# A change to a kernel

A Trainium2 kernel in raw Bass. Each change is traced through the code before it is run; then its result is given, and at the end why.

## The inputs

From the reference program:

~~~python
D_MODEL = 1024
BATCH = 1
SEQ = 512
DEPTH = 1
DEC_BATCH = 1
DEC_SEQ = 32
PAST_LEN = 128
CHUNK = 64
N_HEADS = D_MODEL // 128
HEAD_DIM = 64
V_DIM = 2 * HEAD_DIM
QK_WIDTH = N_HEADS * 2 * HEAD_DIM
V_WIDTH = N_HEADS * V_DIM
ROT_DIM = HEAD_DIM // 4
ROPE_THETA = 500000.0
ATTN_SCALE = HEAD_DIM ** -0.5
Q_BLOCK = 128
POOL_WINDOWS = (2, 4, 8, 16)
N_POOL_GROUPS = 4
POOL_WIDTH = D_MODEL // 2
POOL_GROUP_DIM = POOL_WIDTH // N_POOL_GROUPS
POOL_BUF = max(POOL_WINDOWS) - 1
N_EXPERT_GROUPS = 4
EXPERTS_PER_GROUP = 4
N_EXPERTS = N_EXPERT_GROUPS * EXPERTS_PER_GROUP
EXPERT_TOP_K = 2
EXPERT_HIDDEN = D_MODEL // 2
IN_WIDTH = POOL_WIDTH + 2 * QK_WIDTH + V_WIDTH + 2 * D_MODEL
IN_SPLITS = (POOL_WIDTH, POOL_WIDTH + QK_WIDTH, POOL_WIDTH + 2 * QK_WIDTH, POOL_WIDTH + 2 * QK_WIDTH + V_WIDTH)
RMS_EPS = 1e-6
kernel_name = 'hybrid_pool_diffattn_hiermoe_stream_step'
~~~

The reference program's inputs, by name, type and shape:

~~~text
x_prompt: float32 [1, 512, 1024]
x_sample: float32 [1, 32, 1024]
cache_k: float32 [1, 1, 128, 8, 128]
cache_v: float32 [1, 1, 128, 8, 128]
state_pool: float32 [1, 1, 15, 512]
norm_mix_g: float32 [1, 1024]
w_in: float32 [1, 1024, 5632]
b_gate: float32 [1, 2048]
lambda_q1: float32 [1, 64]
lambda_k1: float32 [1, 64]
lambda_q2: float32 [1, 64]
lambda_k2: float32 [1, 64]
subln_g: float32 [1, 128]
pool_w: float32 [1, 4, 128, 128]
pool_scale: float32 [1, 512]
w_pool_branch: float32 [1, 512, 1024]
w_attn_branch: float32 [1, 1024, 1024]
w_out: float32 [1, 1024, 1024]
norm_ffn_g: float32 [1, 1024]
w_router_group: float32 [1, 1024, 4]
b_router_group: float32 [1, 4]
w_router_expert: float32 [1, 4, 1024, 4]
b_router_expert: float32 [1, 4, 4]
w_expert_gate: float32 [1, 16, 1024, 512]
w_expert_up: float32 [1, 16, 1024, 512]
w_expert_down: float32 [1, 16, 512, 1024]
final_norm_g: float32 [1024]
~~~

## The kernel

This version passes the check below. Parts that the changes do not touch are left out, as marked.

~~~python
import math
from contextlib import ExitStack
import concourse.bass as bass
import numpy as np
from concourse import mybir
F32 = mybir.dt.float32
F32R = mybir.dt.float32r
I32 = mybir.dt.int32
ALU = mybir.AluOpType
ACT = mybir.ActivationFunctionType
AX = mybir.AxisListType
P = 128
D = 1024
KD = D // P
SEQ, DEC, PAST = 512, 32, 128
TOK = SEQ + DEC
HALF = TOK // 2
NT = 5
LAST = P - DEC
HEADS, HD, CHUNK = 8, 64, 64
POOLW, NG, GD, BUF = 512, 4, 128, 15
WINDOWS = (2, 4, 8, 16)
EPS = 1e-6
SCALE = HD ** -0.5
LAM_INIT = 0.8 - 0.6 * math.exp(-0.3 * 0)
ROT, THETA = 16, 500000.0
EXPERTS, EG, EPG, HID = 16, 4, 4, 512
Q0, GATE0 = POOLW, POOLW + 3 * D
NEG = -1e30
CLAMP, BIG_SCALE, BIG_SUM = 1.5e18, 2.0 ** -70, 2.0 ** 116
TILES_PER_EXPERT = -(-TOK // P)
# ... lines 32 to 35 left out
SLOT = 1024
RA, S, RM = 4, 4, 24
C_ID, C_COS, C_SIN, C_INV, C_TRI, C_ONE = 0, 128, 288, 448, 508, 636
C_NEGH, C_NEGA, C_IOTA, C_VAL, C_LIST, C_STEP, C_TILE, C_NONE, C_EPS, C_SLOT, C_W = (
    764, 892, 1020, 1036, 1041, 1051, 1055, 1060, 1061, 1062, 1190)
def constants():
    c = np.zeros((P, C_W), np.float32)
    c[:, C_ID:C_ID + P] = np.eye(P)
    pos = np.arange(NT * P).reshape(NT, P)
    pos[4] = np.concatenate([np.arange(SEQ - LAST, SEQ), PAST + np.arange(DEC)])
# ... lines 46 to 70 left out
def build(nc, a, o):
    base0 = nc.sbuf_base
    base0 = (base0 + 63) // 64 * 64
    K = 1024
    ends = [0]
    def at(name, off, shape, dt=F32):
        n = int(np.prod(shape[1:])) * 4
        ends[0] = max(ends[0], off + n)
        return nc.alloc_sbuf_tensor_at(name, shape, dt, offset=base0 + off)
    def region(off):
        pos = [off]
# ... lines 82 to 85 left out
        take.pos = pos
        return take
    with ExitStack() as ctx:
        sem = lambda n: ctx.enter_context(nc.semaphore(n))
        wh = at("wh", 0, [P, S, SLOT], F32R)
        wl = at("wl", 16 * K, [P, S, SLOT], F32R)
# ... lines 92 to 94 left out
        bg = small("bg", [P, 16])
# ... lines 96 to 99 left out
        nlam = small("nlam", [P, 1])
        rsx = small("rsx", [P, NT])
        mx = small("mx", [P, 2, 2])
        nb = small("nb", [P, 2, 2])
        esum = small("esum", [P, 2, 2])
        rinv = small("rinv", [P, 2, 2])
        ssa = small("ssa", [P, NT, HEADS])
        rsa = small("rsa", [P, NT, HEADS])
        ssb = small("ssb", [P, NT, HEADS])
# ... lines 109 to 119 left out
        HR = 60 * K + 384
        hr = region(HR)
        qkv = hr("qkv", [P, NT, 384])
        E = hr("E", [P, 2, 2, 512])
        Am = hr("Am", [P, 512])
# ... lines 125 to 131 left out
        ath = hr("ath", [P, 4, P], F32R)
        atl = hr("atl", [P, 4, P], F32R)
# ... lines 134 to 136 left out
        xn = r0("xn", [P, 2, D])
        r1 = region(HR)
        dd = r1("dd", [P, NG, TOK])
# ... lines 140 to 146 stand in the diff
        rsq = at("rsq", r2.pos[0], [P, D])
        gt = r2("gt", [P, 2, TOK])
        assert r2.pos[0] <= 99 * K
        r3 = region(HR)
# ... lines 151 to 157 stand in the diff
        hl = r3("hl", [P, 4, P], F32R)
        yb = r3("yb", [P, 2, D])
        oht = r3("oht", [P, 2, NT, EXPERTS])
        assert r3.pos[0] <= 99 * K, r3.pos[0]
        att = at("att", 99 * K, [P, NT, HEADS, P])
        r4 = region(100 * K + 512)
        plh = r4("plh", [P, NG, TOK], F32R)
        pll = r4("pll", [P, NG, TOK], F32R)
        hTh = at("hTh", 119 * K, [P, KD, TOK], F32R)
        hTl = at("hTl", 136 * K, [P, KD, TOK], F32R)
# ... lines 168 to 174 stand in the diff
        h2T = r5("h2T", [P, KD, P])
# ... lines 176 to 181 stand in the diff
        lv = r5("lv", [P, ROWS])
        lw = r5("lw", [P, ROWS])
        rt = r5("rt", [P, 16, NT])
        assert r5.pos[0] <= 203 * K, r5.pos[0]
# ... lines 186 to 192 stand in the diff
        gb = at("gb", 203 * K, [P, D])
        rot = at("rot", 203 * K, [P, 4, 160])
        asq = at("asq", 203 * K + 2560, [P, 2, P])
        bsq = at("bsq", 203 * K + 3584, [P, P])
# ... lines 197 to 199 left out
        ps = ctx.enter_context(nc.psum_tensor("ps", [P, 8, 512], F32))
# ... lines 201 to 203 left out
        raw_in = [sem(f"raw_in{i}") for i in range(RA)]
        raw_h = [sem(f"raw_head{i}") for i in range(RA)]
        hi_done, lo_done, mm_done = sem("hi_done"), sem("lo_done"), sem("mm_done")
# ... lines 207 to 210 left out
        last_mm, ws_act, ws_dve, pool_done, dh_done, dl_done = (sem(n) for n in (
            "last_mm", "ws_act", "ws_dve", "pool_done", "pool_hi", "pool_lo"))
        out_done, lam_s, lam_e, lam_done = sem("out_done"), sem("lam_sums"), sem("lam_exp"), sem("lam_done")
        acc_mm, acc_ev, rope_done, vhi_done, vlo_done, ckv_in, kv_out = (sem(n) for n in (
            "acc_mm", "acc_ev", "rope_done", "vhi_done", "vlo_done", "ckv_in", "kv_out"))
        tr_mm, tr_hi, tr_lo, sc_mm, nb_done, exp_done, am_done, ta_mm, ath_done, atl_done, av_mm, av_ev = (
            sem(n) for n in ("tr_mm", "tr_hi", "tr_lo", "sc_mm", "nb_done", "exp_done", "am_done", "ta_mm",
                             "ath_done", "atl_done", "av_mm", "av_ev"))
        an_done, at_mm, at_hi, at_lo = sem("an_done"), sem("at_mm"), sem("at_hi"), sem("at_lo")
        ab_sum, ab_hi, ab_lo, o_mm, o_ev = (sem(n) for n in (
            "ab_sum", "ab_hi", "ab_lo", "o_mm", "o_ev"))
# ... lines 222 to 227 stand in the diff
            "m_hi", "m_lo", "m_mm", "pool_chain", "pool_go", "xg_mm", "xg_hi", "xg_lo"))
        si_done, hid_done, hid_mm, hid_hi, hid_lo, y_ev = (sem(n) for n in (
            "silu_done", "hid_done", "hid_mm", "hid_hi", "hid_lo", "y_ev"))
        g_in = [sem(f"gather_in{i}") for i in range(2)]
        y_out = [sem(f"y_out{i}") for i in range(2)]
        Y0 = (3 * 16, 2 * 16)
        fy_in = [sem(f"fy_in{i}") for i in range(NT)]
        f_out, f_sum, f_rt, f_done = (sem(n) for n in ("f_out", "f_sum", "f_root", "f_done"))
        s_sum, s_rt, s_done, s_ch = (sem(n) for n in ("sample_sum", "sample_root", "sample_done", "sample_chain"))
        s_inv = sem("sample_inverse")
        id_m = cst[:, C_ID:C_ID + P]
        col = lambda t: slice(P * t, P * t + P) if t < 4 else slice(TOK - P, TOK)
        w_in = a["w_in"][0]
        def columns(w, c0, rows0, rows=4):
            return w[rows0 * P:(rows0 + rows) * P, c0:c0 + 256].rearrange("(k p) n -> p k n", p=P)
        ws, jobs = [], []
        def job(stage, i, views):
            jobs.append((stage, i, list(range(len(ws), len(ws) + len(views)))))
            ws.extend(views)
# ... lines 247 to 272 stand in the diff
            m, q = divmod(n - O0, 4)
            return a["w_out"][0][2 * P * q:2 * P * (q + 1), 512 * m:512 * (m + 1)].rearrange("(k p) n -> p k n", p=P)
        def head_source(h, k):
# ... lines 276 to 282 stand in the diff
        new_k, new_v = o["new_k_prompt"][0, 0], o["new_v_prompt"][0, 0]
# ... lines 284 to 292 left out
        def _(sp):
# ... lines 294 to 351 left out
            def head_out(g):
                sp.wait_ge(rope_done, g + 1)
                sp.sem_inc(sp_go, 1)
                for j, (dp, ds) in enumerate(((new_k, new_ks), (new_v, new_vs))):
                    c = slice(P * (j + 1), P * (j + 2))
                    sp.dma_start(dp[:, g, :].rearrange("(t p) c -> p t c", p=P), qkv[:, 0:4, c]).then_inc(kv_out, 16)
                    sp.dma_start(ds[:, g, :], qkv[LAST:P, 4, c]).then_inc(kv_out, 16)
            for q in range(4):
                load_head(H0 + 4 + q, 1, q)
            with sp.Fori(1, HEADS - 1) as h:
                head_loads(h)
# ... lines 363 to 369 stand in the diff
            sp.dma_start(gb[:], a["norm_ffn_g"][0].partition_broadcast(P)).then_inc(gb_in, 16)
# ... lines 371 to 409 left out
            with sp.If(more > 0):
                with sp.Fori(1, TILES_PER_EXPERT) as j:
                    with sp.Fori(0, EXPERTS // 2) as eh:
# ... lines 413 to 415 left out
                        nxt = sp.snap((2 * eh + 2) % EXPERTS)
# ... lines 417 to 499 left out
            nc.gpsimd.tensor_tensor(ob[r, 4, :], ob[r, 4, :], gb[r], ALU.mult).then_inc(s_done, 1)
# ... lines 501 to 507 stand in the diff
                if n >= O0 + S:
                    act.wait_ge(at_mm, NT)
                    if n >= O0 + S + 2:
                        act.wait_ge(mm_done, O0)
                elif n >= S:
                    act.wait_ge(mm_done, n - S + 1)
                w = words(n)
                nc.scalar.activation(split_slot(n)[0][:, 0:w], rawA[:, n % RA, 0:w], ACT.Copy).then_inc(hi_done, 1)
            split = [0]
            def split_to(n):
                while split[0] <= n:
                    hi(split[0])
                    split[0] += 1
            def root(rows, t, scratch, done):
# ... lines 522 to 524 left out
                nc.scalar.activation(rsx[rows, t:t + 1], rsx[rows, t:t + 1], ACT.Sqrt, scale=1.0 / D,
                                     bias=cst[rows, C_EPS:C_EPS + 1]).then_inc(done, 1)
# ... lines 527 to 532 left out
            for t in range(NT):
                act.wait_ge(xt_mm, t + 1)
                b, n0, c0 = 2 * (t % 4), P if t < 4 else DEC, P * t
# ... lines 536 to 546 left out
            for j, (stage, i, chunks) in enumerate(jobs):
# ... lines 548 to 550 left out
                acc = ps[:, b:b + 4, 0:HALF].rearrange("p (c h) n -> p c h n", c=2)
# ... lines 552 to 555 left out
                else:
                    act.wait_ge(mm_done, chunks[-1] + 1)
                if stage == "u":
                    n1 = SEQ - HALF
# ... lines 560 to 569 stand in the diff
                        nc.scalar.activation(ddh[:], dd[:], ACT.Copy).then_inc(dh_done, 1)
                elif stage == "last":
                    nc.scalar.activation(pst[96:P, :, :], ps[96:P, b:b + 2, :], ACT.Copy).then_inc(ws_act, 1)
                elif stage == "pl":
                    for c in range(2):
# ... lines 575 to 587 stand in the diff
                if w == WH:
# ... lines 589 to 591 left out
                act.wait_ge(mm_done, n - S + 1)
                nc.scalar.activation(wh[:, sl, 0:w], rawA[:, sl, 0:w], ACT.Copy).then_inc(hi_done, 1)
            def evacuate(h):
                for t in range(NT):
                    if t < 4:
                        act.wait_ge(acc_mm, 4 * h + t + 1)
                    else:
                        act.wait_ge(mm_done, H0 + 4 * h + 4)
                    if t == 0 and not (isinstance(h, int) and h == 0):
                        act.wait_ge(kv_out, 64 * h)
# ... lines 602 to 608 stand in the diff
                act.wait_ge(ckv_in, 32 * (g + 1))
                nc.scalar.activation(vh[:, 0:NT, :], qkv[:, :, 2 * P:3 * P], ACT.Copy)
                nc.scalar.activation(vh[:, NT, :], ckv[:, 1, :], ACT.Copy).then_inc(vhi_done, 1)
                nxt(3)
                act.wait_ge(tr_mm, 2 * g + 1)
                nc.scalar.activation(qkh[:, :, 0:SEQ], ps[:, 5:7, :], ACT.Copy).then_inc(tr_hi, 1)
                act.wait_ge(tr_mm, 2 * g + 2)
                v = ps[:, 7, 0:2 * P].rearrange("p (m n) -> p m n", m=2)
# ... lines 617 to 669 stand in the diff
                nc.scalar.activation(mh[:, 2 * m:2 * m + 2, :], mA[:, 2 * m:2 * m + 2, :], ACT.Copy).then_inc(ab_hi, 1)
            split_to(NCH - 1)
            for t in range(NT):
# ... lines 673 to 677 left out
                else:
                    act.wait_ge(lo_done, NCH)
# ... lines 680 to 747 left out
        def _(dve):
            V = nc.vector
            links = [0]
            def link(ins, base=0):
                links[0] += 1
                ins.then_inc(dch, 1)
                dve.wait_ge(dch, base + links[0])
# ... lines 755 to 760 left out
            split = [0]
            def split_to(n):
                while split[0] <= n:
                    lo(split[0])
                    split[0] += 1
# ... lines 766 to 768 left out
            def rows_lo(t):
                b, n0, c0 = 2 * (t % 4), P if t < 4 else DEC, P * t
# ... lines 771 to 788 left out
            for i in range(2):
                ins = V.scalar_tensor_tensor(out=lamv[:, 2 * i, :], in0=lamv[:, 2 * i, :], scalar=1.0,
                                             in1=lamv[:, 2 * i + 1, :], op0=ALU.mult, op1=ALU.mult,
                                             accum_out=lame[:, i:i + 1])
# ... lines 793 to 820 left out
            split_to(6)
            for j, (stage, i, chunks) in enumerate(jobs):
                b = 4 * (j % 2)
# ... lines 824 to 830 stand in the diff
                    dve.wait_ge(dh_done, 1)
                    V.tensor_tensor(ddl[:], dd[:], ddh[:].bitcast(F32), ALU.subtract).then_inc(dl_done, 1)
                if stage == "pl":
                    dve.wait_ge(ws_act, count(act_jobs, j))
                    for c in range(2):
                        g = 2 * i + c
                        ins = V.scalar_tensor_tensor(out=pll[:, g, :].rearrange("p (h n) -> p h n", h=2), in0=acc[:, c],
                                                     scalar=psc[:, g:g + 1],
                                                     in1=plh[:, g, :].bitcast(F32).rearrange("p (h n) -> p h n", h=2),
                                                     op0=ALU.mult, op1=ALU.subtract)
                    ins.then_inc(ws_dve, 1)
                if stage == "pA":
# ... lines 843 to 859 stand in the diff
                sin = cst[:, C_SIN:C_SIN + 160].rearrange("p (t g d) -> p t g d", t=NT, g=4)
                tmp = [rot[:, r, :].rearrange("p (t g d) -> p t g d", t=NT, g=4) for r in range(4)]
                dve.wait_ge(acc_ev, NT * (g + 1))
                V.tensor_tensor(tmp[0], x1, cos, ALU.mult)
                V.tensor_tensor(tmp[1], x2, sin, ALU.mult)
                V.tensor_tensor(tmp[2], x2, cos, ALU.mult)
# ... lines 866 to 871 stand in the diff
                nxt(3)
                dve.wait_ge(tr_hi, 3 * g + 1)
                V.tensor_tensor(qkl[:, :, 0:SEQ], ps[:, 5:7, :], qkh[:, :, 0:SEQ].bitcast(F32), ALU.subtract).then_inc(tr_lo, 1)
                dve.wait_ge(tr_hi, 3 * g + 3)
                w = ps[:, 7, 0:2 * P].rearrange("p (m n) -> p m n", m=2)
                V.tensor_tensor(qkl[:, :, SEQ:TOK], w[:, :, LAST:P], qkh[:, :, SEQ:TOK].bitcast(F32),
# ... lines 878 to 930 stand in the diff
            link(V.tensor_tensor(isb[:], isb[:], fin[:], ALU.mult))
            link(V.tensor_scalar(rsa[:], ssa[:], 2.0 ** -40 / P, 2.0 ** -40 * EPS, ALU.mult, ALU.add))
# ... lines 933 to 935 left out
            V.tensor_scalar(fin[:], ssb[:], one, 2.0 ** -20, ALU.is_lt, ALU.mult).then_inc(ms_done, 1)
# ... lines 937 to 939 left out
            for t in range(NT + 1):
# ... lines 941 to 943 left out
                if t:
                    dve.wait_ge(at_hi, t)
                    v, oh, ol = rows_lo(t - 1)
                    V.scalar_tensor_tensor(out=ol, in0=v, scalar=sbg[:, 0:1], in1=oh, op0=ALU.mult,
                                           op1=ALU.subtract).then_inc(at_lo, 1)
            for m in range(4):
                b = 4 * (m % 2)
                acc = ps[:, b:b + 4, 0:HALF].rearrange("p (c h) n -> p c h n", c=2)
# ... lines 952 to 958 stand in the diff
                                mh[:, 2 * m:2 * m + 2, :].bitcast(F32), ALU.subtract).then_inc(ab_lo, 1)
            split_to(NCH - 1)
            dve.wait_ge(gb_in, 32)
            for t in range(NT):
# ... lines 963 to 968 left out
                if t >= 2:
                    dve.wait_ge(y_out[t % 2], 16 * (t // 2))
# ... lines 971 to 976 stand in the diff
                                 rb[:].unsqueeze(1).broadcast_to([P, NT, 20]), ALU.add))
            iota = cst[:, C_IOTA:C_IOTA + EXPERTS].unsqueeze(1).broadcast_to([P, NT, EXPERTS])
# ... lines 979 to 990 left out
            first_max(ra[1][:], EXPERTS, m1, chosen[:, 0], ra[3][:])
            link(V.scalar_tensor_tensor(out=ra[2][:], in0=chosen[:, 0], scalar=2 * NEG, in1=ra[1][:], op0=ALU.mult, op1=ALU.add))
# ... lines 993 to 998 stand in the diff
            row = lambda c, n: cst[:, c:c + n].unsqueeze(1).unsqueeze(1).broadcast_to([P, 2, NT, n])
            values = cst[:, C_LIST:C_LIST + 2 * NT].rearrange("p (k t) -> p k t", k=2)
            link(V.tensor_tensor(oht[:], chosen[:], kt(values, EXPERTS), ALU.mult))
            dve.wait_ge(pos_mm, 1)
            pos = ps[:, 7, 0:NT * EXPERTS].rearrange("p (t e) -> p t e", t=NT).unsqueeze(1).broadcast_to([P, 2, NT, EXPERTS])
# ... lines 1004 to 1090 left out
        def _(pe):
            T = nc.tensor
            def three(out, sh, sl, mh_, ml_, start, stop, **kw):
                T.matmul(out, sh, mh_, start=start, stop=False, **kw)
                T.matmul(out, sh, ml_, start=False, stop=False, **kw)
                return T.matmul(out, sl, mh_, start=False, stop=stop, **kw)
# ... lines 1097 to 1112 left out
            def stationary(chunk_ids, banks, rhs_h, rhs_l, k_first, k_last):
                k = k_first
                for n in chunk_ids:
# ... lines 1116 to 1125 left out
                    ins.then_inc(mm_done, 1)
                return ins
            for j, (stage, i, chunks) in enumerate(jobs):
                b = 4 * (j % 2)
                if j >= 2:
# ... lines 1131 to 1137 stand in the diff
                elif stage == "last":
                    for k, c1 in enumerate((BUF + SEQ, UW)):
# ... lines 1140 to 1142 left out
                else:
                    pe.wait_ge(lo_done, chunks[0] + 1)
# ... lines 1145 to 1154 left out
            def project(h, j):
                n = H0 + 4 * h + j // 2
                sl, k = (H0 + j // 2) % S, j % 2
                if k == 0:
                    pe.wait_ge(lo_done, n + 1)
                wc = slice(384 * k, 384 * k + 384)
                for t in range(NT):
                    if j == 0:
                        if isinstance(h, int) and h == 0:
                            if t == 0:
                                pe.wait_ge(ws_act, len(act_jobs))
                                pe.wait_ge(ws_dve, len(dve_jobs))
                        else:
                            pe.wait_ge(acc_ev, NT * (h - 1) + t + 1)
                    ins = three(ps[:, t, 0:384], hTh[:, j, col(t)], hTl[:, j, col(t)], wh[:, sl, wc], wl[:, sl, wc],
                                j == 0, j == KD - 1)
                    if j == KD - 1 and t < 4:
                        ins.then_inc(acc_mm, 1)
                if k == 1:
                    ins.then_inc(mm_done, 1)
# ... lines 1175 to 1215 left out
            def values(g, t):
# ... lines 1217 to 1221 left out
                ins.then_inc(av_mm, 1)
            def attend_step(g, s):
                if s >= 2:
                    values(g, s - 2)
                if s < NT:
                    scores(g, s)
                if 1 <= s <= NT:
                    turn_probs(g, s - 1)
# ... lines 1230 to 1253 stand in the diff
                    pe.wait_ge(av_ev, NT * HEADS)
# ... lines 1255 to 1294 left out
            for t in (NT - 2, NT - 1):
                turn_rows(t)
# ... lines 1297 to 1307 stand in the diff
                    ins = T.matmul(ps[:, 4, 0:ROWS], slot_hot[:, k, t, :],
                                   item_hot[:, k, t].rearrange("p j e -> p (j e)"), start=(k == t == 0), stop=(k == 1 and t == NT - 1))
# ... lines 1310 to 1392 left out
~~~

## The check

Each version is built for the chip and then run in the instruction-level simulator with its race detector on. The run must end, and the outputs must be finite and agree with the reference within bounds. A version can fail by a data race, a semaphore race, a deadlock, NaN or inf, wrong values, a read of memory that it has not written, or a refusal by the build. The simulator fills memory that was never written with NaN and refuses most reads of bytes that still belong to an earlier tile.

## Change 1, to the kernel above

~~~diff
--- before.py
+++ after.py
@@ -140,7 +140,6 @@
         ddh = r1("ddh", [P, NG, TOK], F32R)
         ddl = r1("ddl", [P, NG, TOK], F32R)
         B1 = r1("B1", [P, NG, UW])
-        sg = r1("sg", [P, 2, TOK])
         r2 = region(HR)
         mh = r2("mh", [P, KD, TOK], F32R)
         ml = r2("ml", [P, KD, TOK], F32R)
@@ -151,7 +150,7 @@
         xg = r3("xg", [P, 2, D])
         xh = r3("xh", [P, KD, P], F32R)
         xl = r3("xl", [P, KD, P], F32R)
-        slot_hot = at("slot_hot", r3.pos[0], [P, 2, NT, P])
+        slot_hot = at("slot_hot", r3.pos[0], [P, 2, NT, P], F32R)
         hid = r3("hid", [P, HID])
         hsl = r3("hsl", [P, HID])
         hh = r3("hh", [P, 4, P], F32R)
@@ -168,7 +167,7 @@
         mA = at("mA", 153 * K, [P, KD, TOK])
         U = at("U", 153 * K, [P, NG, UW])
         B2 = at("B2", 162 * K, [P, NG - 1, UW])
-        gB = at("gB", 170 * K, [P, KD, TOK])
+        gate = at("gate", 170 * K, [P, KD, TOK])
         rawA = at("rawA", 187 * K, [P, RA, SLOT])
         rawM = at("rawM", 99 * K, [P, RM, SLOT])
         r5 = region(195 * K)
@@ -176,6 +175,7 @@
         lg = r5("lg", [P, NT, EG + EXPERTS])
         ra = [r5(f"ra{i}", [P, NT, EXPERTS]) for i in range(4)]
         chosen = r5("chosen", [P, 2, NT, EXPERTS])
+        cum = r5("cum", [P, NT + 1, EXPERTS])
         pk = r5("pk", [P, 2, NT])
         pj = r5("pj", [P, 2, NT])
         ge = r5("ge", [P, 2, NT, TILES_PER_EXPERT])
@@ -186,7 +186,7 @@
         woh = [at(f"woh{i}", o * K, [P, 2, SLOT], F32R) for i, o in enumerate((99, 119))]
         wol = [at(f"wol{i}", o * K, [P, 2, SLOT], F32R) for i, o in enumerate((107, 127))]
         hb = at("hb", 187 * K, [P, 2, D])
-        item_hot = at("item_hot", 195 * K, [P, 2, NT, TILES_PER_EXPERT, EXPERTS])
+        item_hot = at("item_hot", 195 * K, [P, 2, NT, TILES_PER_EXPERT, EXPERTS], F32R)
         fy = at("fy", 99 * K, [P, NT, 2, D])
         ob = at("ob", 139 * K, [P, NT, D])
         fsq = at("fsq", 159 * K, [P, 2, D])
@@ -222,6 +222,7 @@
         gb_in, h2_done, h2_mm, h2_ev, lg_mm, gd_done, ge_done, sel_done, pos_mm, hot_done, ls_mm, id_done, xg_clear = (
             sem(n) for n in ("gain_in", "h2_done", "h2_mm", "h2_ev", "lg_mm", "gd_done", "ge_done",
                              "sel_done", "pos_mm", "hot_done", "list_mm", "id_done", "xg_clear"))
+        cum_done, gb_mm, gb_ev, gate_done = sem("cum_done"), sem("gate_mm"), sem("gate_ev"), sem("gate_done")
         sp_go = sem("sp_go")
         m_raw = [sem(f"m_raw{i}") for i in range(RM)]
         m_hi, m_lo, m_mm, p_ch, p_go, xg_mm, xg_hi, xg_lo = (sem(n) for n in (
@@ -247,26 +248,30 @@
         for i in range(2):
             job("u", i, [columns(w_in, 256 * i, 4 * q) for q in range(2)])
         for i in range(4):
-            job("gB", i, [columns(w_in, GATE0 + D + 256 * i, 4 * q) for q in range(2)])
+            job("gA", i, [columns(w_in, GATE0 + 256 * i, 4 * q) for q in range(2)])
         jobs.append(("last", 0, []))
         job("pl", 0, [a["pool_w"][0].rearrange("g c e -> c g e")])
         jobs.append(("pl", 1, [len(ws) - 1]))
         for i in range(4):
-            job("gA", i, [columns(w_in, GATE0 + 256 * i, 4 * q) for q in range(2)])
             job("pA", i, [columns(a["w_pool_branch"][0], 256 * i, 0)])
         H0 = len(ws)
-        AB0 = H0 + 4 * HEADS
+        GB0 = H0 + 4 * HEADS
+        AB0 = GB0 + 8
         O0 = AB0 + 8
         NCH = O0 + 8
         act_jobs = [j for j, (s, _, _) in enumerate(jobs) if s != "pA"]
         dve_jobs = [j for j, (s, _, _) in enumerate(jobs) if s in ("pl", "pA")]
         count = lambda js, j: sum(1 for v in js if v <= j)
         WH = 768
+        GATE_BLOCKS = {0: (2,), 2: (3,), 3: (4,), 4: (5,)}
         def words(n):
             if n < H0:
                 return 512 if n == jobs[7][2][0] else SLOT
-            return WH if n < AB0 else SLOT
+            return WH if n < GB0 else SLOT
         def later_source(n):
+            if n < AB0:
+                m, q = divmod(n - GB0, 2)
+                return columns(w_in, GATE0 + D + 256 * m, 4 * q)
             if n < O0:
                 m, q = divmod(n - AB0, 2)
                 return columns(a["w_attn_branch"][0], 256 * m, 4 * q)
@@ -276,7 +281,7 @@
             return w_in[P * k:P * (k + 1), Q0:Q0 + 3 * D].rearrange(
                 "p (s h c) -> p s h c", s=3, h=HEADS)[:, :, h, :]
         def arrival(n):
-            return raw_in[n % RA], 16 * sum(1 for m in range(n + 1) if m % RA == n % RA and not H0 <= m < AB0)
+            return raw_in[n % RA], 16 * sum(1 for m in range(n + 1) if m % RA == n % RA and not H0 <= m < GB0)
         def raw_view(n, src):
             d = rawA[:, n % RA, 0:words(n)]
             return d.rearrange("p (k n) -> p k n", k=src.shape[1])
@@ -363,7 +368,7 @@
             head_loads(HEADS - 1)
             head_out(HEADS - 1)
             sp.wait_ge(ws_act, len(act_jobs))
-            for n in range(AB0 + 4, O0):
+            for n in range(GB0 + 4, O0):
                 src = later_source(n)
                 load(n, src)
             sp.wait_ge(an_done, 1)
@@ -501,7 +506,7 @@
         @block.scalar
         def _(act):
             def hi(n, w=None):
-                if H0 <= n < AB0:
+                if H0 <= n < GB0:
                     act.wait_ge(raw_h[n % RA], 32 * ((n - H0) // 4 + 1))
                 else:
                     act.wait_ge(*arrival(n))
@@ -560,10 +565,10 @@
                     nc.scalar.activation(U[:, 2 * i:2 * i + 2, BUF:BUF + HALF], acc[:, :, 0, :], ACT.Copy)
                     nc.scalar.activation(U[:, 2 * i:2 * i + 2, BUF + HALF:BUF + SEQ], acc[:, :, 1, 0:n1], ACT.Copy)
                     nc.scalar.activation(U[:, 2 * i:2 * i + 2, US:UW], acc[:, :, 1, n1:HALF], ACT.Copy).then_inc(ws_act, 1)
-                elif stage == "gB":
+                elif stage == "gA":
                     for c in range(2):
-                        ins = nc.scalar.activation(gB[:, 2 * i + c, :].rearrange("p (h n) -> p h n", h=2), acc[:, c],
-                                                   ACT.Sigmoid, bias=bg[:, KD + 2 * i + c:KD + 2 * i + c + 1])
+                        ins = nc.scalar.activation(gate[:, 2 * i + c, :].rearrange("p (h n) -> p h n", h=2), acc[:, c],
+                                                   ACT.Sigmoid, bias=bg[:, 2 * i + c:2 * i + c + 1])
                     ins.then_inc(ws_act, 1)
                     if i == 2:
                         act.wait_ge(pool_done, 1)
@@ -575,13 +580,6 @@
                         g = 2 * i + c
                         ins = nc.scalar.activation(plh[:, g, :].rearrange("p (h n) -> p h n", h=2), acc[:, c],
                                                    ACT.Copy, scale=psc[:, g:g + 1])
-                    ins.then_inc(ws_act, 1)
-                elif stage == "gA":
-                    if i:
-                        act.wait_ge(ws_dve, 2 + i)
-                    for c in range(2):
-                        ins = nc.scalar.activation(sg[:, c, :].rearrange("p (h n) -> p h n", h=2), acc[:, c],
-                                                   ACT.Sigmoid, bias=bg[:, 2 * i + c:2 * i + c + 1])
                     ins.then_inc(ws_act, 1)
             def hi_head(q, n, rnd, w=WH):
                 sl = (H0 + q) % S
@@ -602,7 +600,30 @@
                         act.wait_ge(tr_lo, 3 * h)
                         act.wait_ge(vlo_done, h)
                     nc.scalar.activation(qkv[:, t, :], ps[:, t, 0:384], ACT.Copy).then_inc(acc_ev, 1)
-            def attend(g, nxt):
+            def step(g, s):
+                if s >= 2:
+                    act.wait_ge(av_mm, NT * g + s - 1)
+                    nc.scalar.activation(bsq[:], ps[:, 7, 0:P], ACT.Square, scale=BIG_SCALE,
+                                         accum_out=ssb[:, s - 2, bass.ds(g, 1)])
+                    nc.scalar.activation(att[:, s - 2, g, :], ps[:, 7, 0:P], ACT.Copy).then_inc(av_ev, 1)
+                if 1 <= s <= NT:
+                    kb = s if s < NT else 2
+                    act.wait_ge(ta_mm, NT * g + s)
+                    nc.scalar.activation(ath[:, 0:kb, :], ps[:, 7, 0:kb * P].rearrange("p (k n) -> p k n", k=kb),
+                                         ACT.Copy).then_inc(ath_done, 1)
+                if s < NT:
+                    n = P * (s + 1) if s < 4 else 2 * P
+                    act.wait_ge(nb_done, NT * g + s + 1)
+                    if s >= 2:
+                        act.wait_ge(am_done, NT * g + s - 1)
+                    elif not (isinstance(g, int) and g == 0):
+                        act.wait_ge(am_done, NT * g)
+                    for m in range(2):
+                        ins = nc.scalar.activation(E[:, s % 2, m, 0:n], ps[:, 5 + m, 0:n], ACT.Exp,
+                                                   bias=nb[:, s % 2, m:m + 1], scale=SCALE,
+                                                   accum_out=esum[:, s % 2, m:m + 1])
+                    ins.then_inc(exp_done, 1)
+            def attend(g, nxt, gate_blocks={}):
                 act.wait_ge(acc_ev, NT * (g + 1))
                 if not (isinstance(g, int) and g == 0):
                     act.wait_ge(av_mm, NT * g)
@@ -617,53 +638,59 @@
                 nc.scalar.activation(qkh[:, :, SEQ:TOK], v[:, :, LAST:P], ACT.Copy).then_inc(tr_hi, 1)
                 nc.scalar.activation(ckh[:], ps[:, 7, 2 * P:3 * P], ACT.Copy).then_inc(tr_hi, 1)
                 nxt(4)
-                for s in range(NT + 2):
-                    if s >= 2:
-                        act.wait_ge(av_mm, NT * g + s - 1)
-                        nc.scalar.activation(bsq[:], ps[:, 7, 0:P], ACT.Square, scale=BIG_SCALE,
-                                             accum_out=ssb[:, s - 2, bass.ds(g, 1)])
-                        nc.scalar.activation(att[:, s - 2, g, :], ps[:, 7, 0:P], ACT.Copy).then_inc(av_ev, 1)
-                    if 1 <= s <= NT:
-                        kb = s if s < NT else 2
-                        act.wait_ge(ta_mm, NT * g + s)
-                        nc.scalar.activation(ath[:, 0:kb, :], ps[:, 7, 0:kb * P].rearrange("p (k n) -> p k n", k=kb),
-                                             ACT.Copy).then_inc(ath_done, 1)
-                    if s < NT:
-                        n = P * (s + 1) if s < 4 else 2 * P
-                        act.wait_ge(nb_done, NT * g + s + 1)
-                        if s >= 2:
-                            act.wait_ge(am_done, NT * g + s - 1)
-                        elif not (isinstance(g, int) and g == 0):
-                            act.wait_ge(am_done, NT * g)
-                        for m in range(2):
-                            ins = nc.scalar.activation(E[:, s % 2, m, 0:n], ps[:, 5 + m, 0:n], ACT.Exp,
-                                                       bias=nb[:, s % 2, m:m + 1], scale=SCALE,
-                                                       accum_out=esum[:, s % 2, m:m + 1])
-                        ins.then_inc(exp_done, 1)
+                for s in range(NT):
+                    for b in gate_blocks.get(s, ()):
+                        gate_block(b)
+                    step(g, s)
                     if s == 2:
                         nxt(5)
                     if s == 4:
                         nxt(6)
+            def gate_block(b):
+                if b % 2:
+                    act.wait_ge(mm_done, GB0 + b + 1)
+                else:
+                    act.wait_ge(gb_mm, b // 2 + 1)
+                nc.scalar.activation(gate[:, b, :].rearrange("p (h n) -> p h n", h=2),
+                                     ps[:, 2 * (b % 2):2 * (b % 2) + 2, 0:HALF], ACT.Copy).then_inc(gb_ev, 1)
             split_to(H0 + 6)
             act.wait_ge(out_done, 32)
             evacuate(0)
             def head(h, w_next=WH):
                 n = H0 + 4 * h
+                if not (isinstance(h, int) and h == 1):
+                    step(h - 2, NT)
+                    step(h - 2, NT + 1)
                 attend(h - 1, lambda k: hi_head(k % 4, n + k, h + k // 4, WH if k == 3 else w_next))
                 evacuate(h)
-            with act.Fori(1, HEADS - 1) as h:
+            head(1)
+            with act.Fori(2, HEADS - 1) as h:
                 head(h)
             head(HEADS - 1, SLOT)
-            split[0] = AB0 + 3
-            attend(HEADS - 1, lambda k: split_to(AB0 + 3))
+            act.wait_ge(ws_dve, len(dve_jobs))
+            split[0] = GB0 + 3
+            gate_block(0)
+            step(HEADS - 2, NT)
+            gate_block(1)
+            step(HEADS - 2, NT + 1)
+            attend(HEADS - 1, lambda k: split_to({3: GB0 + 3, 4: GB0 + 5, 5: GB0 + 7, 6: AB0 + 1}[k]), GATE_BLOCKS)
+            gate_block(6)
+            step(HEADS - 1, NT)
+            step(HEADS - 1, NT + 1)
             act.wait_ge(ms_done, 1)
             nc.scalar.activation(rsa[:], rsa[:], ACT.Sqrt).then_inc(rt_done, 1)
+            gate_block(7)
             for t in range(NT):
                 act.wait_ge(at_mm, t + 1)
                 b, n0, c0 = 2 * (t % 4), P if t < 4 else DEC, P * t
                 v = ps[:, b:b + 2, :].rearrange("p b (k n) -> p b k n", k=4)[:, :, :, P - n0:P]
                 nc.scalar.activation(hTh[:, :, c0:c0 + n0].rearrange("p (b k) n -> p b k n", b=2), v,
                                      ACT.Copy, scale=sbg[:, 0:1]).then_inc(at_hi, 1)
+            split_to(AB0 + 3)
+            for c in range(KD):
+                if c == 0:
+                    act.wait_ge(gb_ev, KD)
+                nc.scalar.activation(gate[:, c, :], gate[:, c, :], ACT.Sigmoid, bias=bg[:, KD + c:KD + c + 1]).then_inc(gate_done, 1)
             for m in range(4):
                 split_to(AB0 + 2 * m + 4)
                 act.wait_ge(ab_sum, m + 1)
@@ -824,7 +851,7 @@
                 acc = ps[:, b:b + 4, 0:HALF].rearrange("p (c h) n -> p c h n", c=2)
                 if chunks:
                     split_to(min(chunks[-1] + 3, H0 + 2))
-                if stage == "gB" and i < 4:
+                if stage == "gA":
                     for _ in range(4):
                         next(steps, None)
                 if stage == "last":
@@ -843,17 +870,45 @@
                     dve.wait_ge(ws_act, count(act_jobs, j))
                     dve.wait_ge(mm_done, chunks[-1] + 1)
                     V.tensor_tensor(mA[:, 2 * i:2 * i + 2, :].rearrange("p c (h n) -> p c h n", h=2), acc,
-                                    sg[:].rearrange("p c (h n) -> p c h n", h=2), ALU.mult).then_inc(ws_dve, 1)
+                                    gate[:, 2 * i:2 * i + 2, :].rearrange("p c (h n) -> p c h n", h=2),
+                                    ALU.mult).then_inc(ws_dve, 1)
             def lo_head(q, n, w=WH):
                 sl = (H0 + q) % S
                 dve.wait_ge(hi_done, n + 1)
                 V.tensor_tensor(wl[:, sl, 0:w], rawA[:, sl, 0:w], wh[:, sl, 0:w].bitcast(F32),
                                 ALU.subtract).then_inc(lo_done, 1)
             per_head = 1 + 5 * NT
-            def attend(g, base, nxt):
-                def lk(ins):
-                    link(ins, base)
-                links[0] = 0
+            per_tail = 6
+            def step(g, s, lk):
+                if 1 <= s <= NT:
+                    t = s - 1
+                    n = P * (t + 1) if t < 4 else 2 * P
+                    dve.wait_ge(exp_done, NT * g + s)
+                    lk(V.reciprocal(rinv[:, t % 2, :], esum[:, t % 2, :]))
+                    V.tensor_tensor(rinv[:, t % 2, 1:2], rinv[:, t % 2, 1:2], nlam[:], ALU.mult)
+                    lk(V.tensor_scalar(E[:, t % 2, 0, 0:n], E[:, t % 2, 0, 0:n], rinv[:, t % 2, 0:1], None, ALU.mult))
+                    if t:
+                        dve.wait_ge(ta_mm, NT * g + t)
+                    V.scalar_tensor_tensor(out=Am[:, 0:n], in0=E[:, t % 2, 1, 0:n], scalar=rinv[:, t % 2, 1:2],
+                                           in1=E[:, t % 2, 0, 0:n], op0=ALU.mult, op1=ALU.add).then_inc(am_done, 1)
+                if s < NT:
+                    n = P * (s + 1) if s < 4 else 2 * P
+                    dve.wait_ge(sc_mm, NT * g + s + 1)
+                    lk(V.tensor_reduce(mx[:, s % 2, :], ps[:, 5:7, 0:n], AX.X, ALU.max))
+                    V.tensor_scalar(nb[:, s % 2, :], mx[:, s % 2, :], -SCALE, None, ALU.mult).then_inc(nb_done, 1)
+                if 1 <= s <= NT:
+                    kb = s if s < NT else 2
+                    dve.wait_ge(ath_done, NT * g + s)
+                    V.tensor_tensor(atl[:, 0:kb, :], ps[:, 7, 0:kb * P].rearrange("p (k n) -> p k n", k=kb),
+                                    ath[:, 0:kb, :].bitcast(F32), ALU.subtract).then_inc(atl_done, 1)
+                if s >= 2:
+                    dve.wait_ge(av_ev, NT * g + s - 1)
+                    lk(V.tensor_scalar(asq[:, 0, :], att[:, s - 2, g, :], CLAMP, -CLAMP, ALU.min, ALU.max))
+                    ins = V.scalar_tensor_tensor(out=asq[:, 1, :], in0=asq[:, 0, :], scalar=1.0,
+                                                 in1=asq[:, 0, :], op0=ALU.mult, op1=ALU.mult,
+                                                 accum_out=ssa[:, s - 2, bass.ds(g, 1)])
+                    lk(ins)
+            def rope(g, lk):
                 v = qkv[:, :, 0:256].rearrange("p t (g d) -> p t g d", g=4)
                 x1, x2 = v[:, :, :, 0:8], v[:, :, :, 8:16]
                 cos = cst[:, C_COS:C_COS + 160].rearrange("p (t g d) -> p t g d", t=NT, g=4)
@@ -866,6 +921,7 @@
                 lk(V.tensor_tensor(tmp[3], x1, sin, ALU.mult))
                 V.tensor_tensor(x1, tmp[0], tmp[1], ALU.subtract)
                 V.tensor_tensor(x2, tmp[2], tmp[3], ALU.add).then_inc(rope_done, 1)
+            def attend(g, nxt, lk):
                 dve.wait_ge(vhi_done, g + 1)
                 V.tensor_tensor(vl[:, 0:NT, :], qkv[:, :, 2 * P:3 * P], vh[:, 0:NT, :].bitcast(F32), ALU.subtract)
                 V.tensor_tensor(vl[:, NT, :], ckv[:, 1, :], vh[:, NT, :].bitcast(F32), ALU.subtract).then_inc(vlo_done, 1)
@@ -878,53 +934,41 @@
                                 ALU.subtract).then_inc(tr_lo, 1)
                 V.tensor_tensor(ckl[:], ps[:, 7, 2 * P:3 * P], ckh[:].bitcast(F32), ALU.subtract).then_inc(tr_lo, 1)
                 nxt(4)
-                for s in range(NT + 2):
-                    if 1 <= s <= NT:
-                        t = s - 1
-                        n = P * (t + 1) if t < 4 else 2 * P
-                        dve.wait_ge(exp_done, NT * g + s)
-                        lk(V.reciprocal(rinv[:, t % 2, :], esum[:, t % 2, :]))
-                        V.tensor_tensor(rinv[:, t % 2, 1:2], rinv[:, t % 2, 1:2], nlam[:], ALU.mult)
-                        lk(V.tensor_scalar(E[:, t % 2, 0, 0:n], E[:, t % 2, 0, 0:n], rinv[:, t % 2, 0:1], None, ALU.mult))
-                        if t:
-                            dve.wait_ge(ta_mm, NT * g + t)
-                        V.scalar_tensor_tensor(out=Am[:, 0:n], in0=E[:, t % 2, 1, 0:n], scalar=rinv[:, t % 2, 1:2],
-                                               in1=E[:, t % 2, 0, 0:n], op0=ALU.mult, op1=ALU.add).then_inc(am_done, 1)
-                    if s < NT:
-                        n = P * (s + 1) if s < 4 else 2 * P
-                        dve.wait_ge(sc_mm, NT * g + s + 1)
-                        lk(V.tensor_reduce(mx[:, s % 2, :], ps[:, 5:7, 0:n], AX.X, ALU.max))
-                        V.tensor_scalar(nb[:, s % 2, :], mx[:, s % 2, :], -SCALE, None, ALU.mult).then_inc(nb_done, 1)
-                    if 1 <= s <= NT:
-                        kb = s if s < NT else 2
-                        dve.wait_ge(ath_done, NT * g + s)
-                        V.tensor_tensor(atl[:, 0:kb, :], ps[:, 7, 0:kb * P].rearrange("p (k n) -> p k n", k=kb),
-                                        ath[:, 0:kb, :].bitcast(F32), ALU.subtract).then_inc(atl_done, 1)
-                    if s >= 2:
-                        dve.wait_ge(av_ev, NT * g + s - 1)
-                        lk(V.tensor_scalar(asq[:, 0, :], att[:, s - 2, g, :], CLAMP, -CLAMP, ALU.min, ALU.max))
-                        ins = V.scalar_tensor_tensor(out=asq[:, 1, :], in0=asq[:, 0, :], scalar=1.0,
-                                                     in1=asq[:, 0, :], op0=ALU.mult, op1=ALU.mult,
-                                                     accum_out=ssa[:, s - 2, bass.ds(g, 1)])
-                        lk(ins)
+                for s in range(NT):
+                    step(g, s, lk)
                     if s == 2:
                         nxt(5)
                     if s == 4:
                         nxt(6)
-                assert links[0] == per_head
             dve.wait_ge(lam_done, 1)
             dve.wait_ge(out_done, 32)
             split_to(H0 + 6)
-            d0 = links[0]
+            d1 = links[0] + per_head - per_tail
             def head(h, w_next=WH):
                 n = H0 + 4 * h
-                attend(h - 1, d0 + per_head * (h - 1), lambda k: lo_head(k % 4, n + k, WH if k == 3 else w_next))
-            with dve.Fori(1, HEADS - 1) as h:
+                first = isinstance(h, int) and h == 1
+                base = 0 if first else d1 + per_head * (h - 2)
+                if not first:
+                    links[0] = 0
+                lk = lambda ins: link(ins, base)
+                rope(h - 1, lk)
+                if not first:
+                    step(h - 2, NT, lk)
+                    step(h - 2, NT + 1, lk)
+                attend(h - 1, lambda k: lo_head(k % 4, n + k, WH if k == 3 else w_next), lk)
+                assert links[0] == (d1 if first else per_head)
+            head(1)
+            with dve.Fori(2, HEADS - 1) as h:
                 head(h)
             head(HEADS - 1, SLOT)
-            split[0] = AB0 + 3
-            attend(HEADS - 1, d0 + per_head * (HEADS - 1), lambda k: split_to(AB0 + 3))
-            links[0] = d0 + per_head * HEADS
+            links[0] = d1 + per_head * (HEADS - 2)
+            split[0] = GB0 + 3
+            rope(HEADS - 1, link)
+            step(HEADS - 2, NT, link)
+            step(HEADS - 2, NT + 1, link)
+            attend(HEADS - 1, lambda k: split_to({3: GB0 + 3, 4: GB0 + 5, 5: GB0 + 7, 6: AB0 + 1}[k]), link)
+            step(HEADS - 1, NT, link)
+            step(HEADS - 1, NT + 1, link)
             big, one = BIG_SUM / (BIG_SCALE ** -2), 2.0 ** 128 * BIG_SCALE ** 2
             link(V.tensor_scalar(fin[:], ssb[:], big, None, ALU.is_ge))
             link(V.tensor_scalar(isb[:], ssb[:], one, 2.0 ** -40 * BIG_SCALE ** -2 / P, ALU.min, ALU.mult))
@@ -952,7 +996,8 @@
                 four = lambda r: r.rearrange("p c (h n) -> p c h n", h=2)
                 split_to(AB0 + 2 * m + 4)
                 dve.wait_ge(mm_done, AB0 + 2 * m + 2)
-                link(V.tensor_tensor(four(gt[:]), acc, four(gB[:, 2 * m:2 * m + 2, :]), ALU.mult))
+                dve.wait_ge(gate_done, 2 * m + 2)
+                link(V.tensor_tensor(four(gt[:]), acc, four(gate[:, 2 * m:2 * m + 2, :]), ALU.mult))
                 V.tensor_tensor(mA[:, 2 * m:2 * m + 2, :], mA[:, 2 * m:2 * m + 2, :], gt[:], ALU.add).then_inc(ab_sum, 1)
                 dve.wait_ge(ab_hi, m + 1)
                 V.tensor_tensor(ml[:, 2 * m:2 * m + 2, :], mA[:, 2 * m:2 * m + 2, :],
@@ -971,6 +1016,7 @@
                     dve.wait_ge(h2_mm, t - 1)
                 V.scalar_tensor_tensor(out=hb[:, t % 2, :], in0=x[:, t, :], scalar=rsx[:, t:t + 1], in1=gb[:],
                                        op0=ALU.mult, op1=ALU.mult).then_inc(h2_done, 1)
+            V.memset(cum[:, 0, :], 0.0)
             dve.wait_ge(lg_mm, NT)
             bc = lambda r, n: r.unsqueeze(2).broadcast_to([P, NT, n])
             link(V.tensor_tensor(lg[:], ps[:, 6, 0:NT * 20].rearrange("p (t n) -> p t n", t=NT),
@@ -993,6 +1039,13 @@
             first_max(ra[2][:], EXPERTS, m2, chosen[:, 1], ra[3][:])
             link(V.tensor_tensor(ra[1][:], chosen[:, 0], chosen[:, 1], ALU.add))
             V.tensor_tensor(ra[1][:], ra[1][:], bc(cst[:, C_VAL:C_VAL + NT], EXPERTS), ALU.mult).then_inc(sel_done, 1)
+            dve.wait_ge(sel_done, 1)
+            link(V.tensor_copy(cum[:, 1, :], ra[1][:, 0, :]))
+            for t in range(1, NT):
+                ins = V.tensor_tensor(cum[:, t + 1, :], cum[:, t, :], ra[1][:, t, :], ALU.add)
+                if t < NT - 1:
+                    link(ins)
+            ins.then_inc(cum_done, 1)
             V.tensor_tensor(rt[:, 8:12, :].rearrange("p g t -> p t g"), gl, bc(gmax, EG), ALU.subtract)
             V.tensor_tensor(rt[:, 12, :], m2, m1, ALU.subtract).then_inc(gd_done, 1)
             kt = lambda r, n: r.unsqueeze(3).broadcast_to([P, 2, NT, n])
@@ -1131,7 +1184,10 @@
                     pe.wait_ge(ws_act, count(act_jobs, j - 2))
                     if count(dve_jobs, j - 2):
                         pe.wait_ge(ws_dve, count(dve_jobs, j - 2))
-                if stage in ("u", "gB", "gA"):
+                if stage == "pA" and i == 0:
+                    pe.wait_ge(ws_act, count(act_jobs, j - 1))
+                    pe.wait_ge(ws_dve, count(dve_jobs, j - 1))
+                if stage in ("u", "gA"):
                     stationary(chunks, b, hTh, hTl, 0, KD - 1)
                 elif stage == "pA":
                     stationary(chunks, b, plh, pll, 0, NG - 1)
@@ -1230,24 +1286,55 @@
             for j in range(KD):
                 project(0, j)
             def head(h):
-                project(h, 0)
-                project(h, 1)
+                for j in range(2):
+                    project(h, j)
+                    if not (isinstance(h, int) and h == 1):
+                        attend_step(h - 2, NT + j)
                 turn(h - 1)
                 project(h, 2)
-                for s in range(NT + 2):
+                for s in range(NT):
                     attend_step(h - 1, s)
-                    if s + 3 < KD:
-                        project(h, s + 3)
-            with pe.Fori(1, HEADS - 1) as h:
+                    project(h, s + 3)
+            head(1)
+            with pe.Fori(2, HEADS - 1) as h:
                 head(h)
             head(HEADS - 1)
+            def gate_block(b):
+                if b < 2:
+                    pe.wait_ge(acc_ev, NT * (HEADS - 1) + 2 * b + 2)
+                else:
+                    pe.wait_ge(gb_ev, b - 1)
+                for k in range(KD):
+                    n = GB0 + 2 * (b // 2) + k // 4
+                    if k % 4 == 0:
+                        pe.wait_ge(lo_done, n + 1)
+                    c0 = 256 * (k % 4) + P * (b % 2)
+                    for h in range(2):
+                        tc = slice(HALF * h, HALF * (h + 1))
+                        ins = three(ps[:, 2 * (b % 2) + h, 0:HALF], wh[:, n % S, c0:c0 + P], wl[:, n % S, c0:c0 + P],
+                                    hTh[:, k, tc], hTl[:, k, tc], k == 0, k == KD - 1)
+                    if b % 2 and k == 3:
+                        ins.then_inc(mm_done, 1)
+                ins.then_inc(mm_done if b % 2 else gb_mm, 1)
+            gate_block(0)
+            attend_step(HEADS - 2, NT)
+            gate_block(1)
+            attend_step(HEADS - 2, NT + 1)
             turn(HEADS - 1)
-            for s in range(NT + 2):
+            for s in range(NT):
+                for b in GATE_BLOCKS.get(s, ()):
+                    gate_block(b)
                 attend_step(HEADS - 1, s)
+            gate_block(6)
+            attend_step(HEADS - 1, NT)
+            attend_step(HEADS - 1, NT + 1)
+            gate_block(7)
             for t in range(NT):
                 pe.wait_ge(an_done, t + 1)
                 if t == 0:
                     pe.wait_ge(acc_ev, NT * HEADS)
+                if t < 2:
+                    pe.wait_ge(gb_ev, KD - 1 + t)
                 if t == 2:
                     pe.wait_ge(exp_done, NT * HEADS)
                 if t == 3:
@@ -1297,11 +1384,13 @@
                 logits(t)
             pe.wait_ge(sel_done, 1)
             ones, tri = cst[:, C_ONE:C_ONE + P], cst[:, C_TRI:C_TRI + P]
-            for t in range(NT + 1):
-                for j in range(min(t + 1, NT)):
-                    ins = T.matmul(ps[:, 7, 16 * t:16 * t + 16], tri if j == t else ones, ra[1][:, j, :],
-                                   start=(j == 0), stop=(j == min(t, NT - 1)))
-            ins.then_inc(pos_mm, 1)
+            T.matmul(ps[:, 7, 0:NT * EXPERTS], tri, ra[1][:].rearrange("p t e -> p (t e)"), start=True, stop=False,
+                     skip_group_check=True)
+            pe.wait_ge(cum_done, 1)
+            T.matmul(ps[:, 7, 0:NT * EXPERTS], ones, cum[:, 0:NT, :].rearrange("p t e -> p (t e)"), start=False, stop=True,
+                     skip_group_check=True)
+            T.matmul(ps[:, 7, NT * EXPERTS:(NT + 1) * EXPERTS], ones, cum[:, NT, :], start=True, stop=True,
+                     skip_group_check=True).then_inc(pos_mm, 1)
             for k in range(2):
                 pe.wait_ge(hot_done, k + 1)
                 for t in range(NT):
~~~

### Trace

1. The diff in order.
- `sg` goes from region r1.
- `slot_hot` and `item_hot` become F32R.
- `gB` becomes `gate`, at the same address and size.
- `cum` [P,6,16] joins r5.
- Four semaphores appear: `cum_done`, `gb_mm`, `gb_ev`, `gate_done`.
- The job list loses the second-gate stage. That gate becomes chunks GB0..GB0+7 after the heads; `words`, `later_source`, `arrival`, `hi` and the sp load range follow.
- Scalar, vector and PE move attention steps NT and NT+1 of head h-2 into `head(h)`, and run `gate_block`s in banks 0-3 in the last head.
- Scalar copies raw gates, then applies Sigmoid. Vector waits for `gate_done`.
- Vector builds `cum`; PE forms positions with three matmuls in bank 7.

2. Numbering. Chunks: u 4, gA 8, pl 1, pA 4, so H0=17, GB0=49, AB0=57, O0=65, NCH=73. H0 % 4 is 1, as with the old H0=25. `jobs[7]` is still the first "pl". `act_jobs` are jobs 0-8 (9 increments of `ws_act`); `dve_jobs` are 7-12 (6 of `ws_dve`). After the removals, "pl" on scalar keeps one `ins.then_inc(ws_act, 1)`.

3. Does pA0 read `plh`/`pll` before pl1 wrote them? It is job 9, and the general wait reaches only job 7. The new `count(act_jobs, j - 1)` = 9 and `count(dve_jobs, j - 1)` = 2 cover job 8. pA1 to pA3 follow on the in-order PE. The vector pA multiply waits `ws_act` 9, past all gA sigmoids, so `gate` is written before it is read.

4. `gate` reuse. `gate_block(0)` overwrites `gate[:, 0]`, which pA0 read. Scalar first runs `act.wait_ge(ws_dve, len(dve_jobs))`, value 6, after all pA reads. Size is 8*544*4 = 17408 bytes, 170K to 187K exactly, clear of `mA` and `rawA`.

5. Space in r5: h2T 4096, lg 400, ra 1280, chosen 640, cum 384, pk and pj 80, ge 200, lv and lw 640 (ROWS = 80 from the "(j e)" operand), rt 320. The sum is 8040 against 8192. `region`'s rounding is left out; rounding each to 64 bytes gives 4096+448+1280+640+384+128+256+640+320 = 8192, which still meets `<= 203 * K`. `item_hot`, 3200 bytes, lies within h2T as before.

6. Vector link counts. Steps 0..4 link 1, 3, 5, 5, 5 = 19; rope links 1; step 5 links 4 and step 6 links 2. Head 1 gives 20 = 26 - 6, so `links[0] == d1` holds with base 0. Head 2: 1+6+19 = 26 with base d1. Head 7: base d1+130. The tail starts at d1+156. All agree.

7. Moved tail steps: can the next head overwrite their operands? Values of h-2 read `vh`/`vl`; scalar's attend(h-1) writes `vh` only after `act.wait_ge(av_mm, NT * g)`, which counts all five values of h-2, and vector's `vl` follows `vhi_done`. E slot 0 at step (g,0) waits `am_done` NT*g. `Am` at t=0 has no direct wait, but the vector's step (g-1,5) already waited `ath_done`, which followed `ta_mm`. rope uses bytes 0-2559 at 203K and asq starts at 2560. PE's order within bank 7 remains values, turn, then the next head's turn.

8. Could the moved steps deadlock? At head 2, PE's `project(2,0)` needs `acc_ev` 6..10. Scalar produces these in `evacuate(1)`, before `step(0,5)`. Vector blocks in `rope(1)` for `acc_ev` 10, which evacuation reaches without vector's step 5. Vector step 5 needs `exp_done` 5, already issued. `nxt(4)` needs chunk 0 finished, which `project(h,1)` did before `turn`; `nxt(5)` and `nxt(6)` need projections 3 and 5, issued after steps 0 and 2. No cycle forms.

9. Gate blocks. Head 7 splits GB0..GB0+2 early, so blocks 0 and 1 have chunks 49 and 50. Block 0 writes banks 0-1 after `acc_ev` 37, block 1 banks 2-3 after 39: both evacuated. Block 1 increments `mm_done` at k=3 and the end, to GB0+2, matching scalar's `GB0 + b + 1`. `nxt(3)` supplies chunk 52 for blocks 2 and 3. `nxt(4)` splits to 54, needing `mm_done` 51: block 1 gives it before `turn(7)`. `nxt(5)` splits to 56, needing 53: block 3 at s=2 gives it on PE ahead of that step, and scalar evacuates it first. `nxt(6)` splits to 58, needing 55: block 5 at s=4 gives it. Blocks 6 and 7 use chunks 55 and 56, ready. Bank reuse waits `gb_ev` b-1, exactly the block two before.

10. After attention, row turns t=0 and t=1 wait `gb_ev` 7 and 8, freeing banks 0-1 and 2-3. Scalar overwrites `hTh` after `at_mm`, and the Trainium skill's TensorE page says matmuls complete in program order, so block 7 has read it. `split_to(AB0 + 3)` needs `mm_done` 57, reached by block 7. Sigmoid waits `gb_ev` 8, and vector's `gate_done` 2m+2 covers both channel blocks. Bias columns KD+c match the moved columns.

11. Loads. sp loads 53..64 after `head_out(7)`, needing only `rope_done` 8. `arrival` excludes the head range consistently. The bodies of `head_loads` and `load` are left out; printed calls give no conflict.

12. Routing. `cum[:, 0]` is zeroed, `cum[:, t+1]` is the running sum with a link between dependent adds, and `cum_done` is on the last. PE reads `cum` after it; the earlier memset precedes many linked vector operations. tri times block t plus ones times `cum[t]` equals the old loop's sum; the last matmul gives the total. Does its `start=True` in bank 7 damage columns 0-79? The PSUM page of the Trainium skill says the flag clears bits, not data, and accumulation there is over. Integer counts are exact in fp32.

13. F32R hot tensors: both operands of the list matmul change together, so dtypes match. Their writers are left out but write under these names. Whether rounding hurts the list values is open: token numbers need about 11 bits, and the kernel's high/low splits suggest F32R keeps roughly that much or more.

14. Weighing: no printed access is unordered and no counter disagrees. The riskiest new access is the reuse of `gate` by block 0, closed by `act.wait_ge(ws_dve, len(dve_jobs))`. Remaining doubt lies in F32R precision and unseen load lines. A pass is forecast.

Verdict before the run: it passes the check (chance of passing: 83 in 100).

### Result

The version passed the check.

## Why change 1 passed

A near version failed with a data race:

~~~text
RaceCondition: Single-core race (core 0)
READ(plh_110) without proper synchronization with prior op WRITE(plh_110) which is Activation instruction #52, but this READ is only synchronized with Activation instructions through #51.
Prior Instruction I-1277 : ACT Activation wait:S[mm_done]>=13 out=[dt.float32r@plh_110_set+1088:[[2176, 128], [1, 544]]] in=[dt.float32@ps_set:[[4096, 128], [512, 2], [1, 272]], 0, dt.float32@psc_54_set+2:[[4, 128], [1, 1]], 0] func=ActivationFunctionType.Copy 
[cut]
~~~

From that version to this one:

~~~diff
--- before.py
+++ after.py
@@ -1040,4 +1040,5 @@
             link(V.tensor_tensor(ra[1][:], chosen[:, 0], chosen[:, 1], ALU.add))
             V.tensor_tensor(ra[1][:], ra[1][:], bc(cst[:, C_VAL:C_VAL + NT], EXPERTS), ALU.mult).then_inc(sel_done, 1)
+            dve.wait_ge(sel_done, 1)
             link(V.tensor_copy(cum[:, 1, :], ra[1][:, 0, :]))
             for t in range(1, NT):
@@ -1184,4 +1185,7 @@
                     if count(dve_jobs, j - 2):
                         pe.wait_ge(ws_dve, count(dve_jobs, j - 2))
+                if stage == "pA" and i == 0:
+                    pe.wait_ge(ws_act, count(act_jobs, j - 1))
+                    pe.wait_ge(ws_dve, count(dve_jobs, j - 1))
                 if stage in ("u", "gA"):
                     stationary(chunks, b, hTh, hTl, 0, KD - 1)
~~~

The change removes the gA job that stood before each pA, so pA0 (job 9) now follows pl1 (job 8) directly. The general PE wait uses `count(act_jobs, j - 2)`, which reaches job 7: `ws_act` 8 and `ws_dve` 1. It says nothing of pl1, which writes groups 2 and 3 of `plh` and `pll`, both read by `stationary(chunks, b, plh, pll, 0, NG - 1)`.

In the kernel before the change gA0 stood between pl1 and pA0, so `j - 2` was pl1 itself.

The near version lacks the block `if stage == "pA" and i == 0`. Its message names an Activation write at `plh_110_set+1088`, that is 2*544, group 2: pl1's first write, waiting `mm_done` >= 13 (4 + 8 + 1 chunks). The read was synchronized only through Activation #51. The reader's name is cut; it is PE's pA0, since the vector's pl1 read waits `ws_act` 9 and the repair orders no other reader of `plh`. The added waits, `ws_act` 9 and `ws_dve` 2, close both halves.

The deciding rule, from code and message, is that a wait on a counter does not cover what the producing engine issues after the increments counted. The near version also lacks `dve.wait_ge(sel_done, 1)`; the VectorE page says the DRAIN does not make a same-engine read-after-write safe. That gap alone was not run.

On a chip. No chip run of this version is shown, and a pass in the simulator leaves that open.

The trace in hindsight. The forecast was right, and step 3 decided it: job 9, general wait reaching only job 7, new values 9 and 2, all recounted correctly.

Step 11 is false: "needing only `rope_done` 8". The printed code also has `sp.wait_ge(ws_act, len(act_jobs))`, value 9, before the loads of 53 to 64.

Step 1 is loose in naming vector among the engines that run `gate_block`s: only scalar and PE have that function.

Step 12 leaves one access unexamined: `cum[:, 1, :]` copies `ra[1]` straight after the vector wrote it, closed by `dve.wait_ge(sel_done, 1)`.

Steps 11 and 13 rest on left-out lines (load bodies, hot-tensor writers), and step 13 guesses the F32R precision. The pass settles both doubts for this check only. The counts in steps 2, 5, 6, 9 and 10 hold on recount.

To carry over. When a change removes jobs from a list whose waits use a fixed distance such as `j - 2`, recount for each consumer which producer that distance now reaches, and look for a wait that covers the nearer one.
